# A change to a kernel

A Trainium2 kernel in Tile. Each change is traced through the code before it is run; then its result is given, and at the end why.

## The inputs

From the reference program:

~~~python
D_MODEL = 1024
BATCH = 1
SEQ = 1024
DEPTH = 1
SSM_HEADS = 16
SSM_HEAD_DIM = 64
SSM_WIDTH = SSM_HEADS * SSM_HEAD_DIM
SSM_GROUPS = 2
SSM_STATE = 128
CONV_WIDTH = 4
CHUNK = 128
CONV_DIM = SSM_WIDTH + 2 * SSM_GROUPS * SSM_STATE
ATT_HEADS = 16
ATT_HEAD_DIM = 64
ATT_WIDTH = ATT_HEADS * ATT_HEAD_DIM
Q_BLOCK = 128
MIX_WIDTH = SSM_WIDTH + ATT_WIDTH
D_FF = 4 * D_MODEL
SPLITS = [SSM_WIDTH,
          SSM_WIDTH + CONV_DIM,
          SSM_WIDTH + CONV_DIM + SSM_HEADS,
          SSM_WIDTH + CONV_DIM + SSM_HEADS + ATT_WIDTH,
          SSM_WIDTH + CONV_DIM + SSM_HEADS + 2 * ATT_WIDTH,
          SSM_WIDTH + CONV_DIM + SSM_HEADS + 3 * ATT_WIDTH]
IN_COLS = SPLITS[-1] + ATT_HEADS
DEEPNORM_ALPHA = (2.0 * DEPTH) ** 0.25
DEEPNORM_BETA = (8.0 * DEPTH) ** -0.25
LN_EPS = 1e-5
RMS_EPS = 1e-5
kernel_name = "hymba_ssd_fox_deepnorm_adaln"
_drawn_inputs = setup_inputs
def setup_inputs(seed: int = 0) -> dict:
    key = jax.random.key(seed)
    ks = jax.random.split(key, 24)
    f32 = jnp.float32
    nrm = lambda k, shape, s: jax.random.normal(k, shape, f32) * s
    dt0 = jnp.exp(jax.random.uniform(ks[6], (DEPTH, SSM_HEADS), f32,
                                     np.log(1e-3).astype(np.float32), np.log(1e-1).astype(np.float32)))
    return {
        "x": nrm(ks[0], (BATCH, SEQ, D_MODEL), 1.0),
        "c": nrm(ks[1], (BATCH, D_MODEL), 1.0),
        "w_ada": nrm(ks[2], (DEPTH, D_MODEL, 6 * D_MODEL), 0.5 * D_MODEL ** -0.5),
        "b_ada": nrm(ks[3], (DEPTH, 6 * D_MODEL), 0.01),
        "w_in": nrm(ks[4], (DEPTH, D_MODEL, IN_COLS), D_MODEL ** -0.5),
        "conv_w": nrm(ks[5], (DEPTH, CONV_WIDTH, CONV_DIM), CONV_WIDTH ** -0.5),
        "conv_b": nrm(ks[7], (DEPTH, CONV_DIM), 0.01),
        "dt_bias": dt0 + jnp.log(-jnp.expm1(-dt0)),
        "a_log": jnp.log(jax.random.uniform(ks[8], (DEPTH, SSM_HEADS), f32, 1.0, 16.0)),
        "d_skip": 1.0 + nrm(ks[9], (DEPTH, SSM_HEADS), 0.1),
        "ssm_norm_w": 1.0 + nrm(ks[10], (DEPTH, SSM_WIDTH), 0.05),
        "f_bias": jax.random.uniform(ks[11], (DEPTH, ATT_HEADS), f32, 1.0, 4.0),
        "attn_norm_w": 1.0 + nrm(ks[12], (DEPTH, ATT_WIDTH), 0.05),
        "w_out": nrm(ks[13], (DEPTH, MIX_WIDTH, D_MODEL), DEEPNORM_BETA * MIX_WIDTH ** -0.5),
        "ln1_g": 1.0 + nrm(ks[14], (DEPTH, D_MODEL), 0.05),
        "ln1_b": nrm(ks[15], (DEPTH, D_MODEL), 0.01),
        "w_ff_in": nrm(ks[16], (DEPTH, D_MODEL, D_FF), D_MODEL ** -0.5),
        "w_ff_out": nrm(ks[17], (DEPTH, D_FF, D_MODEL), DEEPNORM_BETA * D_FF ** -0.5),
        "ln2_g": 1.0 + nrm(ks[18], (DEPTH, D_MODEL), 0.05),
        "ln2_b": nrm(ks[19], (DEPTH, D_MODEL), 0.01),
    }
def setup_inputs(seed=0):
    import zlib
    import numpy as np
    out = dict(_drawn_inputs(seed))
    spreads = {}
    factors = {'b_ada': 3.593,
     'conv_b': 8.0,
     'ssm_norm_w': 3.402,
     'attn_norm_w': 3.369,
     'ln1_b': 5.587,
     'ln2_b': 5.694}
    for name, (base, spread) in spreads.items():
        noise = np.random.default_rng([zlib.crc32(name.encode()), seed]).standard_normal(out[name].shape)
        drawn = base * np.exp(spread * noise) if base else spread * noise
        out[name] = __import__('jax').numpy.asarray(drawn.astype(out[name].dtype))
    for name, factor in factors.items():
        out[name] = (out[name] * factor).astype(out[name].dtype)
    return out
~~~

## The kernel

This version passes the check below. Parts that the changes do not touch are left out, as marked.

~~~python
from contextlib import ExitStack, contextmanager
import concourse.bass as bass
import concourse.tile as tile
from concourse import mybir
from concourse.masks import make_identity
from concourse._compat import with_exitstack
F32 = mybir.dt.float32
F32R = mybir.dt.float32r
BF16 = mybir.dt.bfloat16
AF = mybir.ActivationFunctionType
ALU = mybir.AluOpType
PSUM = bass.MemoryType.PSUM
DRAM = bass.MemoryType.DRAM
P = 128
D = 1024
T = 1024
KT = D // P
TB = T // P
NH = 16
NPAIR = 8
NF = 32
ALPHA = 2.0 ** 0.25
LN_EPS = 1e-5
RMS_EPS = 1e-5
NEG = -1.0e30
TAPS = None
@with_exitstack
def layer_kernel(ctx, tc, x, xT, cols, rows3, w_ada, b_ada, w_in, w_dtf, w_out, ln_rows, w1, w2, out):
    nc = tc.nc
    def tap(name, t):
        if TAPS is not None and name in TAPS:
            shape = list(t.shape)
            o = nc.dram_tensor(f"tap_{name}", shape, F32, kind="ExternalOutput").ap()
            nc.sync.dma_start(out=o, in_=t)
    cst = ctx.enter_context(tc.tile_pool(name="cst", bufs=1))
    sb = ctx.enter_context(tc.tile_pool(name="sb", bufs=1))
    sm = ctx.enter_context(tc.tile_pool(name="sm", bufs=4))
    ps = ctx.enter_context(tc.tile_pool(name="ps", bufs=1, space=PSUM))
    dr = ctx.enter_context(tc.tile_pool(name="dr", bufs=1, space=DRAM))
    SLOTS = {"hx": 8, "qk": 8, "v": 4, "w": 3, "raw": 2, "P": 5, "pt": 4, "cum": 2, "misc": 3, "ex": 3}
    def T4(tag, name, dt=F32, shape=(P, 1024)):
        return sb.tile(list(shape), dt, name=name, tag=tag, bufs=SLOTS[tag])
    def R4(tag, name, shape=(P, 1024)):
        return T4(tag, name, F32R, shape)
    PB = {"mm": 1, "S": 2, "t": 2, "o": 1}
    def PT(tag, name, shape=(P, 512), dt=F32):
        return ps.tile(list(shape), dt, name=name, tag=tag, bufs=PB[tag])
    def mm(o, l, r, start, stop):
        nc.tensor.matmul(o, l, r, start=start, stop=stop)
    def load(o, i):
        return nc.sync.dma_start(out=o, in_=i)
    store = load
    @contextmanager
    def after(ins):
        with tc.issue_after(ins.ins):
            yield
    def split(raw, hi, lo, hi_eng="pool", scale=None, lo_eng="dve"):
        if scale is None:
            if hi_eng == "pool":
                nc.gpsimd.tensor_scalar(hi, raw, 1.0, 1.0, op0=ALU.mult, op1=ALU.mult)
            elif hi_eng == "act":
                nc.scalar.copy(hi, raw)
            else:
                nc.vector.tensor_copy(hi, raw)
            eng = nc.vector if lo_eng == "dve" else nc.gpsimd
            eng.tensor_tensor(lo, raw, hi.bitcast(F32), op=ALU.subtract)
        else:
            nc.scalar.activation(hi, raw, AF.Copy, scale=scale)
            nc.vector.scalar_tensor_tensor(lo, raw, scale, hi.bitcast(F32), op0=ALU.mult, op1=ALU.subtract)
    identf = cst.tile([P, P], F32, name="identf")
    make_identity(nc, identf)
    identb = cst.tile([P, P], BF16, name="identb")
    nc.vector.tensor_copy(identb, identf)
    ones = cst.tile([P, P], F32, name="ones")
    nc.vector.memset(ones, 1.0)
    tri = cst.tile([P, P], F32, name="tri")
    nc.gpsimd.affine_select(tri, ones, pattern=[[1, P]], compare_op=ALU.is_ge, fill=0.0, base=0,
                            channel_multiplier=-1)
    maskf = cst.tile([P, P], F32, name="maskf")
# ... lines 80 to 82 left out
    maskb = cst.tile([P, P], BF16, name="maskb")
    nc.vector.tensor_copy(maskb, maskf)
    mhalf = cst.tile([P, 8], F32, name="mhalf")
    nc.vector.memset(mhalf, -0.5)
    sgn = cst.tile([P, 32], F32, name="sgn")
    nc.vector.memset(sgn[:, :16], 1.0)
    nc.vector.memset(sgn[:, 16:], -1.0)
    col = cst.tile([P, 156], F32, name="col")
# ... lines 91 to 97 left out
    c_act = cst.tile([P, KT], F32, name="c_act")
    nc.scalar.activation(c_act, col[:, 0:8], AF.Silu)
    SH1, SC1, G1, SH2, SC2, G2 = range(6)
    mod_t = cst.tile([P, 6, KT], F32, name="mod_t")
    def ada_sum(sec, j, tag, name):
        raw = T4(tag, "raw_ada", shape=(P, KT, P))
        load(raw, w_ada[sec * 8 + j])
        nc.gpsimd.tensor_tensor(raw, raw, c_act.unsqueeze(2).broadcast_to([P, KT, P]), op=ALU.mult)
        red = sb.tile([P, P], F32, name="ada_red", tag="q2", bufs=4)
        nc.vector.tensor_reduce(red, raw.rearrange("p k c -> p c k"), axis=mybir.AxisListType.X, op=ALU.add)
        return red
    hT = []
    marks = {}
    ADA_TAGS = ["P"] * 5 + ["pt"] * 4 + ["cum"] * 2 + ["P"] * 5
    HI_DVE = 5
    PE_ADA = 2
    def h_tile(j):
# ... lines 115 to 129 left out
        t = sb.tile([P, 2, T], F32R, name="h_hl", tag="hx", bufs=SLOTS["hx"])
# ... lines 131 to 134 left out
    def ada_rest(sec, j):
# ... lines 136 to 138 left out
        if sec in (G1, G2):
            mm(pst, ones, red, True, True)
            if j == 0:
                gsum[sec] = dr.tile([P, 1024], F32, name=f"grow{sec}")
            g = sb.tile([P, P], F32, name="ada_g", tag="q2", bufs=4)
# ... lines 144 to 150 left out
    def ada_some(n):
        for g in pend:
            next(g, None)
        pend.clear()
        for _ in range(min(n, len(rest))):
            g = ada_rest(*rest.pop(0))
            next(g)
            pend.append(g)
    def w_prep(src, hi_eng="pool", tag="w"):
        raw = T4("raw", "raw_w", shape=(P, KT, P))
        ld = load(raw, src)
        w = []
        for kh in range(2):
            t = R4(tag, "w_hl", (P, 2, 4, P))
            split(raw[:, kh * 4:kh * 4 + 4, :], t[:, 0], t[:, 1], hi_eng)
            w.append(t)
        return w, ld
    def wk_(w, k):
        return w[k // 4][:, 0, k % 4, :], w[k // 4][:, 1, k % 4, :]
    def proj(w, half, M=P, o=None, tag="mm", ks=range(KT)):
        if o is None:
            o = PT(tag, "mm_ps")
        ts = slice(half * 512, half * 512 + 512)
        for k in ks:
            whi, wlo = wk_(w, k)
            mm(o[:M], whi, hT[k][0][:, ts], k == 0, False)
            mm(o[:M], whi, hT[k][1][:, ts], False, False)
            mm(o[:M], wlo, hT[k][0][:, ts], False, k == KT - 1)
        return o
    h_tile(0)
    dtf_w = T4("misc", "dtf_w", shape=(P, KT, 32))
    load(dtf_w, w_dtf)
    dtf_t = R4("misc", "dtf_hl", (P, 2, KT, 32))
    split(dtf_w, dtf_t[:, 0], dtf_t[:, 1], "dve")
    ZI, XI, QI, KI, VI = 0, 8, 20, 28, 36
    w_first = [w_prep(w_in[XI + 8], "dve")[0]]
    for j in range(1, KT):
        h_tile(j)
    row3 = cst.tile([P, 48], F32, name="row3")
    load(row3, rows3.partition_broadcast(P))
    dtfb = row3[:, 0:32]
    alog = row3[:, 32:48]
    dtf_raw = T4("misc", "dtf_raw")
    for half in range(2):
        o = proj([dtf_t[:, :, 0:4, :], dtf_t[:, :, 4:8, :]], half, 32, tag=("mm", "o")[half])
        nc.vector.tensor_copy(dtf_raw[:32, half * 512:half * 512 + 512], o[:32])
    tp = PT("t", "t_ps", (P, 8, 32))
    for b in range(TB):
        nc.tensor.transpose(tp[:, b, :], dtf_raw[:32, b * P:(b + 1) * P], identf[:32, :32])
    dtn = cst.tile([P, 8, 32], F32, name="dtn")
    nc.vector.tensor_tensor(dtn, tp, dtfb.unsqueeze(1).broadcast_to([P, 8, 32]), op=ALU.add)
    nc.vector.tensor_tensor(dtn, dtn, sgn.unsqueeze(1).broadcast_to([P, 8, 32]), op=ALU.mult)
    wk = T4("misc", "wk", shape=(P, 4, 256))
    u, s_, s2, q_ = (wk[:, i, :] for i in range(4))
    av = dtn.rearrange("p a b -> p (a b)")
# ... lines 206 to 216 left out
    nc.vector.scalar_tensor_tensor(av, q_, 2.0, u, op0=ALU.mult, op1=ALU.add)
    an = cst.tile([P, 16], F32, name="an")
    nc.scalar.activation(an, alog, AF.Exp)
    al = cst.tile([P, 8, 32], F32, name="al")
    nc.vector.tensor_scalar(an, an, -1.0, None, op0=ALU.mult)
    nc.vector.tensor_tensor(al[:, :, :16], dtn[:, :, :16], an.unsqueeze(1).broadcast_to([P, 8, 16]), op=ALU.mult)
    nc.vector.tensor_copy(al[:, :, 16:], dtn[:, :, 16:])
    cst_ps = PT("t", "cs_ps", (P, 2, 8, 32))
    csp, ttp = cst_ps[:, 0], cst_ps[:, 1]
    for o, w in ((csp, tri), (ttp, ones)):
        mm(o.rearrange("p a b -> p (a b)"), w, al.rearrange("p a b -> p (a b)"), True, True)
    cs = cst.tile([P, 8, 32], F32, name="cs")
    tot = cst.tile([P, 8, 32], F32, name="tot")
    nc.vector.tensor_copy(tot, ttp)
    nc.vector.tensor_copy(cs, csp)
    dte = cst.tile([P, 8, 16], F32, name="dte")
    nc.vector.tensor_tensor(dte, tot[:, :, :16], cs[:, :, :16], op=ALU.subtract)
    nc.scalar.activation(dte, dte, AF.Exp)
    etot = cst.tile([P, 8, 16], F32, name="etot")
    nc.scalar.activation(etot, tot[:, :, :16], AF.Exp)
    rowd = dr.tile([32, T], F32, name="rowd")
    def row_form(first):
        rows = T4("misc", "rows")
        for hb in range(2):
            rp = PT("t", "r_ps")
            for b in range(4):
                nc.tensor.transpose(rp[:16, b * P:(b + 1) * P], cs[:, hb * 4 + b, first:first + 16], identf)
            nc.vector.tensor_copy(rows[:16, hb * 512:hb * 512 + 512], rp[:16])
        load(rowd[first:first + 16, :], rows[:16])
    row_form(0)
    def forget_rows():
        off = cst.tile([P, 8, 16], F32, name="off")
        nc.vector.tensor_copy(off[:, 0, :], tot[:, 0, 16:])
        for b in range(1, 7):
            nc.vector.tensor_tensor(off[:, b, :], off[:, b - 1, :], tot[:, b, 16:], op=ALU.add)
        nc.vector.tensor_tensor(cs[:, 1:, 16:], cs[:, 1:, 16:], off[:, 0:7, :], op=ALU.add)
        row_form(16)
# ... lines 254 to 273 left out
    def z_tile(i):
        w, _ = w_prep(w_in[ZI + i])
        z = T4("qk", "z_s")
        for half in range(2):
            o = proj(w, half, tag="t")
            nc.scalar.activation(z[:, half * 512:half * 512 + 512], o, AF.Silu)
        return z
    persist = ["P", "P", "P", "P", "P", "pt"]
    CT, BN, CBM = [], [], []
    def group_prep(g):
        wb = w_first[0] if g == 0 else None
        bT = conv_tile(8 + g, "qk", "qk", wb, PT("S", "b_ps", (P, 1024)) if g == 0 else None)
        cT = conv_tile(10 + g, "qk", persist[3 * g], None, PT("S", "c_ps", (P, 1024)) if g == 0 else None)
# ... lines 287 to 295 left out
        nc.vector.tensor_tensor(cbm, cbp, tri.unsqueeze(1).broadcast_to([P, 8, P]), op=ALU.mult)
# ... lines 297 to 299 left out
    yd = dr.tile([16, P, T], F32, name="yd")
# ... lines 301 to 346 left out
    FR_AT = 0
# ... lines 348 to 350 left out
    xz = [(conv_tile(0, "qk", "qk", w_x), z_tile(0))]
    for p in range(NPAIR - 1):
        wn = w_prep(w_in[XI + p + 1])[0]
        ssd(p, *xz[p])
        xz.append((conv_tile(p + 1, "qk", "qk", wn), z_tile(p + 1)))
# ... lines 356 to 360 left out
    def qkv(p, st):
        ws = [w_prep(w_in[QI + p])]
        yield
        for n, idx, scale in (("q", KI + p, 0.125), ("k", VI + p, 1.0), ("v", None, None)):
# ... lines 365 to 372 left out
            for half in range(2):
# ... lines 374 to 378 left out
                if idx is not None:
                    e = sm.tile([P, 512], F32, name="qk_e", tag="o_half", bufs=2)
# ... lines 381 to 400 left out
    def probs(st, h, g, cum):
# ... lines 402 to 404 left out
        for i in range(2):
            tb = 2 * g + i
            W = (tb + 1) * P
# ... lines 408 to 423 left out
            m = sm.tile([P, 4], F32, name="m", tag="m", bufs=6)
# ... lines 425 to 432 left out
    def swap(st, h, g):
        q1 = st["q"][h]
        t0 = 2 * g * P
        q2 = sb.tile([P, 256], F32R, name="q2", tag="q2", bufs=4)
        store(q2[0:64, :].bitcast(F32), q1[64:128, t0:t0 + 256].bitcast(F32))
        store(q2[64:128, :].bitcast(F32), q1[0:64, t0:t0 + 256].bitcast(F32))
        st.setdefault("q2", {})[h, g] = q2
# ... lines 440 to 459 left out
    def finish(p, g, o, yT):
        gs = slice(g * 256, g * 256 + 256)
        for h in range(2):
            mine = slice(h * 64, h * 64 + 64)
            other = slice(64 - h * 64, 128 - h * 64)
            ot = sm.tile([P, 256], F32, name="o_half", tag="o_2", bufs=2)
# ... lines 466 to 473 left out
    def mod_row(sec, tag, name):
        g = T4(tag, name)
        bb = T4("v", "b_row")
        load(g, gsum[sec])
        load(bb, b_ada[sec * 1024:(sec + 1) * 1024].unsqueeze(0).broadcast_to([P, 1024]))
        nc.vector.scalar_tensor_tensor(g, g, 1.0, bb, op0=ALU.add, op1=ALU.add)
        return g
    def row(i, tag, name):
        r = T4(tag, name) if tag != "hx" else sb.tile([P, 1024], F32, name=name, tag="hx", bufs=SLOTS["hx"])
        load(r, ln_rows[i:i + 1, :].broadcast_to([P, 1024]))
        return r
    def wout_prep(k, tag):
        raw = T4("raw", "raw_o")
        load(raw, w_out[k * P:(k + 1) * P, :])
        if tag == "hx":
            t = sb.tile([P, 2, 1024], F32R, name="wo_hl", tag="hx", bufs=SLOTS["hx"])
# ... lines 490 to 499 left out
    def y_block(part, tb, rtag):
        raw = T4(rtag, "y_raw", shape=(P, KT, P))
# ... lines 502 to 509 left out
        red = sb.tile([P, P], F32, name="sq_red", tag="q2", bufs=4)
        nc.vector.tensor_reduce(red, raw.rearrange("p k t -> p t k"), axis=mybir.AxisListType.X, op=ALU.add)
        return [parts, red]
    def y_rms(y):
        o = PT("S" if "last" in marks else "t", "rms_ps", (P, 2))
        mm(o[:, 0:1], y[1], ones[:, 0:1], True, True)
        r = sm.tile([P, 2], F32, name="r_rms", tag="r_rms", bufs=4)
        nc.vector.tensor_scalar(r[:, 0:1], o[:, 0:1], 1.0 / 1024.0, RMS_EPS, op0=ALU.mult, op1=ALU.add)
        nc.gpsimd.tensor_tensor(r[:, 1:2], r[:, 0:1], mhalf[:, 0:1], op=ALU.pow)
        y[1] = r[:, 1:2]
    def out_mm(o, y, wo, half, ks):
        ds = slice(half * 512, half * 512 + 512)
        for k in ks:
            yhi, ylo = y[0][k // 4][:, 0, k % 4, :], y[0][k // 4][:, 1, k % 4, :]
            mm(o, yhi, wo[k][0][:, ds], k == 0, False)
            mm(o, yhi, wo[k][1][:, ds], False, False)
            mm(o, ylo, wo[k][0][:, ds], False, k == KT - 1)
    u0d = dr.tile([TB, P, D], F32, name="u0d")
# ... lines 528 to 533 left out
        for tb in range(TB):
# ... lines 535 to 562 left out
    PIECES = {p: (0, 3, 1, 3) for p in range(NPAIR)}
    PIECES[6] = (2, 2, 3, 1)
    PIECES[7] = (0, 1, 2, 3)
    WO_STEP = 3
    Y1_AT = 5
    SSD_AT = 3
    QK_DONE = 13
    Q_DONE = 9
    part1 = {}
    sts = [dict() for _ in range(NPAIR)]
    for i, _ in enumerate(qkv(0, sts[0])):
# ... lines 574 to 579 left out
    def start(unit):
        p, g, h = unit
        if g == 0 and h == 0:
            for hh in range(2):
                cum = T4("cum", "cumrow")
                marks["cum"] = load(cum, rowd[16 + 2 * p + hh:17 + 2 * p + hh, :].broadcast_to([P, T]))
                cums[hh] = cum
            ys[p] = T4("misc", "y_attT")
        return probs(sts[p], h, g, cums[h])
    done = {}
    def fills():
        for p in range(1, NPAIR):
            done[p] = 0
            for _ in qkv(p, sts[p]):
                done[p] += 1
                yield
            done[p] = 99
        yield from out_ssm(part1)
    fill = fills()
    def fill_to(p, count):
        while done.get(p, 0) < count:
            next(fill)
# ... lines 602 to 604 left out
    ops = None
# ... lines 606 to 614 left out
        for _ in range(PIECES[p][g]):
# ... lines 616 to 626 left out
    g2t = cst.tile([P, 8], F32, name="g2t")
    b2t = cst.tile([P, 8], F32, name="b2t")
# ... lines 629 to 631 left out
    def norm(u, o=None, act=False):
        st = sm.tile([P, 2, 6], F32, name="bn", tag="bn", bufs=2)
        mv = sm.tile([P, 4], F32, name="mv", tag="mv", bufs=2)
        for i in range(2):
            ds = slice(i * 512, i * 512 + 512)
            if o is not None:
                nc.vector.tensor_tensor(u[:, ds], u[:, ds], o[i], op=ALU.add)
            nc.vector.bn_stats(st[:, i, :], u[:, ds])
        nc.vector.bn_aggr(mv[:, 0:2], st)
        nc.vector.tensor_scalar(mv[:, 2:3], mv[:, 1:2], LN_EPS, None, op0=ALU.add)
        nc.gpsimd.tensor_tensor(mv[:, 3:4], mv[:, 2:3], mhalf[:, 0:1], op=ALU.pow)
        if act is None:
            return mv
        if act:
            nc.vector.scalar_tensor_tensor(mv[:, 2:3], mv[:, 0:1], -1.0, mv[:, 3:4], op0=ALU.mult, op1=ALU.mult)
            nc.scalar.activation(u, u, AF.Identity, bias=mv[:, 2:3], scale=mv[:, 3:4])
        else:
            nc.vector.tensor_scalar(u, u, mv[:, 0:1], mv[:, 3:4], op0=ALU.subtract, op1=ALU.mult)
    for _ in fill:
        pass
    wo = part1["wo"]
    g1row = mod_row(G1, "v", "g1row")
    x2d = dr.tile([TB, P, D], F32, name="x2d")
    def add(eng, o, a, b):
        eng.tensor_tensor(o, a, b, op=ALU.add)
    def sub(eng, o, a, b):
        eng.tensor_tensor(o, a, b, op=ALU.subtract)
    def HX(name, dt=F32, shape=(P, 4, 512)):
        return sb.tile(list(shape), dt, name=name, tag="hx", bufs=SLOTS["hx"])
    hb_hl = {o: [HX("h2_hl", F32R, (P, 2, 2, 512)) for _ in range(2)] for o in (1, 2, 3)}
    hf = [HX("h2_f") for _ in range(2)]
    t2f = [T4("ex", "h2_t2", shape=(P, 2, 512)) for _ in range(2)]
    t3f = [T4(tag, "h2_t3", shape=(P, 2, 512)) for tag in ("ex", "P")]
    def to_h2(tb, u):
        js = slice(tb % 4 * P, (tb % 4 + 1) * P)
        eng = nc.vector if tb == TB - 1 else nc.gpsimd
        hts = []
        for hb in range(2):
            tp = PT("S", "t_ps")
            for b in range(4):
                k = hb * 4 + b
                nc.tensor.transpose(tp[:, b * P:(b + 1) * P], u[:, k * P:(k + 1) * P], identf)
            if tb < 4:
                ht = hf[hb][:, :, js]
            else:
                ht = sm.tile([P, 4, P], F32, name="h2_t", tag="o_half", bufs=2)
            for b in range(4):
                k = hb * 4 + b
                nc.scalar.activation(ht[:, b, :], tp[:, b * P:(b + 1) * P], AF.Identity, bias=b2t[:, k:k + 1],
                                     scale=g2t[:, k:k + 1])
            hts.append(ht)
            o = (1, 2)[hb] if tb < 4 else (None, 3)[hb]
            if o:
                for i in range(2):
                    t = hb_hl[o][i]
                    split(ht[:, 2 * i:2 * i + 2, :], t[:, :, 0, js], t[:, :, 1, js], "act")
        if tb >= 4:
            b12, b22 = hts
            for i in range(2):
                ks = slice(2 * i, 2 * i + 2)
                t1, t4 = hf[0][:, ks, js], hf[1][:, ks, js]
                sub(eng, t1, b12[:, ks, :], t1)
                sub(eng, t3f[i][:, :, js], b22[:, ks, :], b12[:, ks, :])
                sub(eng, t2f[i][:, :, js], b22[:, ks, :], t1)
                sub(eng, t4, t4, t2f[i][:, :, js])
        store(x2d[tb], u)
    y = part1["y"]
    y_rms(y)
    before = None
    for tb in range(TB):
        ynext = y_block(1, tb + 1, "cum") if tb + 1 < TB else None
        u = T4("misc", "u1")
        load(u, u0d[tb])
        xt = T4("raw", "x_t")
        load(xt, x[tb * P:(tb + 1) * P, :])
        for half in range(2):
            ds = slice(half * 512, half * 512 + 512)
            o = PT(("mm", "o", "t", "t")[(2 * tb + half) % 4], "mm_ps")
            out_mm(o, y, wo, half, range(KT))
            if half == 1 and ynext is not None:
                y_rms(ynext)
            nc.vector.scalar_tensor_tensor(u[:, ds], o, y[1], u[:, ds], op0=ALU.mult, op1=ALU.add)
            nc.gpsimd.tensor_tensor(u[:, ds], u[:, ds], g1row[:, ds], op=ALU.mult)
            nc.vector.scalar_tensor_tensor(u[:, ds], xt[:, ds], ALPHA, u[:, ds], op0=ALU.mult, op1=ALU.add)
        norm(u)
        if before is not None:
            to_h2(*before)
        before = (tb, u)
        y = ynext
    to_h2(*before)
    NP = NF // 2
    NS = NP - 2
    DOUBLES = (2, 2, 2, 1)
    adr = [dr.tile([7, P, 2, 512], F32, name=f"ad{i}") for i in range(NS // 2)]
    adl = dr.tile([4, P, 1024], F32, name="adl")
    def hop(o, k):
        t = hb_hl[o]
        if len(t) == 2:
            return t[k // 2][:, k % 2, 0, :], t[k // 2][:, k % 2, 1, :]
        return t[k][:, 0, :], t[k][:, 1, :]
    def h_split(o, src, tags):
        hb_hl[o] = []
        for k in range(4):
            t = R4(tags[k], "h2_s", (P, 2, 512))
            split(src(k), t[:, 0, :], t[:, 1, :], "act")
            hb_hl[o].append(t)
    optags = ["P", "P", "v", "P", "w", "P", "v", "P"]
    opn = [0]
    def w1_ops(n):
        tag = ("raw", "cum")[n % 2]
        r = []
        for i in range(2):
            t = T4(tag, "raw_w", shape=(P, KT, P))
            with after(marks["y", 1, 7]):
                load(t, w1[2 * n + i])
            r.append(t)
        a11, a12, a21, a22 = r[0][:, 0:4, :], r[0][:, 4:8, :], r[1][:, 0:4, :], r[1][:, 4:8, :]
        def op(src):
            t = R4(optags[opn[0] % len(optags)], "w_op", (P, 2, 4, P))
            opn[0] += 1
            split(src, t[:, 0], t[:, 1], "act")
            return t
        yield 1, op(a11)
        yield 2, op(a12)
        s3 = sm.tile([P, 4, P], F32, name="w_s3", tag="o_half", bufs=2)
        sub(nc.gpsimd, s3, a11, a21)
        add(nc.gpsimd, a21, a21, a22)
        sub(nc.gpsimd, a11, a21, a11)
        sub(nc.gpsimd, a12, a12, a11)
        yield 5, op(a21)
        yield 6, op(a11)
        yield 4, op(a22)
        yield 7, op(s3)
        yield 3, op(a12)
    class Pair:
        def __init__(self, n):
            self.n = n
            self.w = w1_ops(n)
            if n % 2:
                xy, zv = PT("S", "f_ps", (P, 1024)), PT("S", "f_ps", (P, 1024))
                self.bank = {"X": xy[:, :512], "Y": xy[:, 512:], "Z": zv[:, :512], "V": zv[:, 512:]}
            else:
                self.bank = {b: PT(t, "f_ps") for b, t in zip("XYZV", ("mm", "o", "t", "t"))}
            self.e = [T4("ex", "f_e", shape=(P, 2, 512)) for _ in range(2)]
            self.c = HX("a_c")
            self.s = None
        def product(self, bank, first, last):
            o = self.bank[bank]
            i, w = next(self.w)
            for k in range(4):
                bhi, blo = hop(i, k)
                whi, wlo = w[:, 0, k, :], w[:, 1, k, :]
                for m, (l, r) in enumerate(((whi, bhi), (whi, blo), (wlo, bhi))):
                    nc.tensor.matmul(o, l, r, start=first and k == 0 and m == 0, stop=last and k == 3 and m == 2,
                                     skip_group_check=True)
        def run(self, steps):
            bank, (e0, e1), c = self.bank, self.e, self.c
            p1, p5, u2, u3 = e0[:, 0, :], e0[:, 1, :], e1[:, 0, :], e1[:, 1, :]
            def square(i):
                nc.vector.scalar_tensor_tensor(c[:, i, :], c[:, i, :], 0.0, c[:, i, :], op0=ALU.max, op1=ALU.mult)
            for st in steps:
                if st == 1:
                    self.product("X", True, False)
                    nc.scalar.copy(p1, bank["X"])
                elif st == 2:
                    self.product("Y", True, True)
                    add(nc.vector, c[:, 0, :], bank["Y"], p1)
                    square(0)
                elif st == 5:
                    self.product("Z", True, False)
                    nc.scalar.copy(p5, bank["Z"])
                elif st == 6:
                    self.product("X", False, False)
                    nc.scalar.copy(u2, bank["X"])
                elif st == 4:
                    self.product("V", True, True)
                elif st == 7:
                    self.product("X", False, True)
                    nc.scalar.copy(u3, bank["X"])
                    add(nc.vector, c[:, 1, :], bank["V"], u3)
                    square(1)
                    add(nc.vector, c[:, 2, :], p5, u3)
                    square(2)
                elif st == 3:
                    self.product("Z", False, True)
                    add(nc.vector, c[:, 3, :], bank["Z"], u2)
                    square(3)
                    self.out()
        def out(self):
            n, c = self.n, self.c
            if n >= NS:
                f = 2 * (n - NS)
                for i, (ff, th) in enumerate(((0, 0), (1, 0), (1, 1), (0, 1))):
                    store(adl[f + ff, :, th * 512:th * 512 + 512], c[:, i, :])
                return
            ad, at = adr[n // 2], n % 2
            store(ad[0:3, :, at, :].rearrange("o p c -> p o c"), c[:, 0:3, :])
            s, t = (T4("misc", "a_s", shape=(P, 2, 512)) for _ in range(2))
            a11, a12, a22, a21 = (c[:, i, :] for i in range(4))
            add(nc.gpsimd, s[:, 0, :], a21, a22)
            sub(nc.gpsimd, s[:, 1, :], s[:, 0, :], a11)
            store(ad[3:5, :, at, :].rearrange("o p c -> p o c"), s)
            sub(nc.gpsimd, t[:, 0, :], a11, a21)
            sub(nc.gpsimd, t[:, 1, :], a12, s[:, 1, :])
            store(ad[5:7, :, at, :].rearrange("o p c -> p o c"), t)
    ORDER = (1, 2, 5, 6, 4, 7, 3)
    first = [Pair(0), Pair(1)]
    for p in first:
        p.run(ORDER[:2])
    h_split(5, lambda k: hf[0][:, k, :], ["qk"] * 4)
    h_split(6, lambda k: t2f[k // 2][:, k % 2, :], ["qk"] * 4)
    h_split(4, lambda k: hf[1][:, k, :], ["v", "v", "w", "w"])
    h_split(7, lambda k: t3f[k // 2][:, k % 2, :], ["pt"] * 4)
    for p in first:
        p.run(ORDER[2:])
    for n in range(2, NP):
        Pair(n).run(ORDER)
    AD = {1: 0, 2: 1, 4: 2, 5: 3, 6: 4, 7: 5, 3: 6}
    wtags = ["raw", "raw", "cum", "cum", "ex", "ex", "ex", "w", "w", "w"]
    wn = [0]
    w2r = w2.rearrange("(n i p) d -> p i n d", i=2, p=P)
    def w2_double(d):
        r = {}
        for key, i, h in ((11, 0, 0), (22, 1, 1), (21, 1, 0), (12, 0, 1)):
            t = T4(wtags[wn[0] % len(wtags)], "raw_w2", shape=(P, 2, 512))
            wn[0] += 1
            with after(marks["y", 1, 7]):
                load(t, w2r[:, i, 2 * d:2 * d + 2, h * 512:h * 512 + 512])
            r[key] = t
        return r
    def pieces(r):
        yield 1, r[11]
        yield 3, r[22]
        yield 2, r[21]
        sub(nc.gpsimd, r[11], r[12], r[11])
        sub(nc.gpsimd, r[12], r[22], r[12])
        sub(nc.gpsimd, r[22], r[22], r[11])
        yield 6, r[22]
        yield 7, r[12]
        yield 5, r[11]
        sub(nc.gpsimd, r[21], r[21], r[22])
        yield 4, r[21]
    Q = {}
    atags = ["pt", "P"]
    d0 = 0
    for gi, gd in enumerate(DOUBLES):
        last = gi == len(DOUBLES) - 1
        ds_ = range(d0, d0 + gd)
        d0 += gd
        its = [pieces(w2_double(d)) for d in ds_]
        for step in range(7):
            ops = []
            for d, it in zip(ds_, its):
                i, src = next(it)
                bhl = [R4("qk", "w2_op", (P, 2, 512)) for _ in range(2)]
                split(src, bhl[0], bhl[1], "act")
                al_ = T4("v", "a_ld", shape=(P, 2, 512))
                load(al_, adr[d][AD[i]])
                ahl = [R4(t, "a_op", (P, 2, 512)) for t in atags]
                split(al_, ahl[0], ahl[1], "act")
                ops.append((ahl, bhl))
            if gi == 0:
                Q[i] = HX("q_acc")
            for jj in range(2):
                o = PT("S", "s_ps", (P, 1024))
                for h in range(2):
                    js = slice((2 * jj + h) * P, (2 * jj + h + 1) * P)
                    oh = o[:, h * 512:h * 512 + 512]
                    todo = [(l, r) for ahl, bhl in ops for n in range(2)
                            for l, r in ((ahl[0][:, n, js], bhl[0][:, n, :]), (ahl[0][:, n, js], bhl[1][:, n, :]),
                                         (ahl[1][:, n, js], bhl[0][:, n, :]))]
                    for m, (l, r) in enumerate(todo):
                        mm(oh, l, r, m == 0, m == len(todo) - 1)
                q = Q[i][:, 2 * jj:2 * jj + 2, :].rearrange("p j c -> p (j c)")
                if gi == 0:
                    nc.scalar.copy(q, o)
                else:
                    add(nc.vector, q, q, o)
            if last:
                if i == 2:
                    add(nc.vector, Q[2], Q[2], Q[1])
                elif i == 6:
                    add(nc.vector, Q[6], Q[6], Q[1])
                elif i == 7:
                    add(nc.vector, Q[7], Q[7], Q[6])
                elif i == 5:
                    add(nc.vector, Q[3], Q[3], Q[6])
                    add(nc.vector, Q[3], Q[3], Q[5])
                    add(nc.vector, Q[5], Q[5], Q[7])
                elif i == 4:
                    add(nc.vector, Q[4], Q[4], Q[7])
        if gi == 0:
            with after(marks["y", 1, 7]):
                ln1g = row(0, "misc", "ln1g")
                ln1b = row(1, "misc", "ln1b")
            nc.gpsimd.tensor_scalar(ln1g, ln1g, ALPHA, 1.0, op0=ALU.mult, op1=ALU.mult)
            nc.gpsimd.tensor_scalar(ln1b, ln1b, ALPHA, 1.0, op0=ALU.mult, op1=ALU.mult)
            resd = dr.tile([TB, P, D], F32, name="resd")
            for tb in range(TB):
                x2 = T4("misc", "x2")
                load(x2, x2d[tb])
                nc.gpsimd.tensor_tensor(x2, x2, ln1g, op=ALU.mult)
                nc.gpsimd.tensor_tensor(x2, x2, ln1b, op=ALU.add)
                store(resd[tb], x2)
        if gi == 2:
            with after(marks["y", 1, 7]):
                g2row = mod_row(G2, "misc", "g2row")
                ln2g = row(2, "misc", "ln2g")
                ln2b = row(3, "misc", "ln2b")
    fa, fw = [], []
    for i in range(4):
        al_ = T4("v", "a_ld")
        load(al_, adl[i])
        ahl = [R4(t, "a_op") for t in atags]
        split(al_, ahl[0], ahl[1], "act")
        fa.append(ahl)
        f = 2 * NS + i
        rw = T4(wtags[i], "raw_w2")
        with after(marks["y", 1, 7]):
            load(rw, w2[f * P:(f + 1) * P, :])
        nc.gpsimd.tensor_tensor(rw, rw, g2row, op=ALU.mult)
        whl = [R4("qk", "w2_op") for _ in range(2)]
        split(rw, whl[0], whl[1], "act")
        fw.append(whl)
    def norm2(us, oh):
        st = sm.tile([P, 2, 6], F32, name="bn", tag="bn", bufs=2)
        mv = sm.tile([P, 4], F32, name="mv", tag="mv", bufs=2)
        for i in range(2):
            add(nc.vector, us[i], us[i], oh[i])
            nc.vector.bn_stats(st[:, i, :], us[i])
        nc.vector.bn_aggr(mv[:, 0:2], st)
        nc.vector.tensor_scalar(mv[:, 2:3], mv[:, 1:2], LN_EPS, None, op0=ALU.add)
        nc.gpsimd.tensor_tensor(mv[:, 3:4], mv[:, 2:3], mhalf[:, 0:1], op=ALU.pow)
        return mv
    for tb in range(TB):
        us = [Q[i][:, tb % 4, :] for i in ((2, 3) if tb < 4 else (4, 5))]
        rs = T4(("w", "ex")[tb % 2], "res")
        with after(marks["y", 1, 7]):
            load(rs, resd[tb])
        for h, u in enumerate(us):
            ds = slice(h * 512, h * 512 + 512)
            nc.gpsimd.tensor_tensor(u, u, g2row[:, ds], op=ALU.mult)
            add(nc.gpsimd, u, u, rs[:, ds])
    for tb in range(TB):
        ts = slice(tb * P, (tb + 1) * P)
        us = [Q[i][:, tb % 4, :] for i in ((2, 3) if tb < 4 else (4, 5))]
        last = tb == TB - 1
        oh = [PT("S", "s_ps"), PT("S", "s_ps")]
        for half in range(2):
            ds = slice(half * 512, half * 512 + 512)
            for i in range(4):
                mm(oh[half], fa[i][0][:, ts], fw[i][0][:, ds], i == 0, False)
                mm(oh[half], fa[i][0][:, ts], fw[i][1][:, ds], False, False)
                mm(oh[half], fa[i][1][:, ts], fw[i][0][:, ds], False, i == 3)
        mv = norm2(us, oh)
        if not last:
            nc.vector.scalar_tensor_tensor(mv[:, 2:3], mv[:, 0:1], -1.0, mv[:, 3:4], op0=ALU.mult, op1=ALU.mult)
        for h, u in enumerate(us):
            ds = slice(h * 512, h * 512 + 512)
            if last:
                nc.vector.scalar_tensor_tensor(u, u, mv[:, 0:1], ln2g[:, ds], op0=ALU.subtract, op1=ALU.mult)
                nc.vector.scalar_tensor_tensor(u, u, mv[:, 3:4], ln2b[:, ds], op0=ALU.mult, op1=ALU.add)
            else:
                eng = (nc.gpsimd, nc.vector)[h]
                nc.scalar.activation(u, u, AF.Identity, bias=mv[:, 2:3], scale=mv[:, 3:4])
                eng.tensor_tensor(u, u, ln2g[:, ds], op=ALU.mult)
                eng.tensor_tensor(u, u, ln2b[:, ds], op=ALU.add)
            store(out[ts, ds], u)
_OUTS = [((1024, 1024), "float32")]
def prepare(inputs):
    import numpy as np
    n = {k: np.asarray(v) for k, v in inputs.items()}
    cc = np.ascontiguousarray
    def cols(w, first, count):
        return w[:, first:first + count * 128].reshape(8, 128, count, 128).transpose(2, 1, 0, 3)
    x = n["x"][0]
    w_in = n["w_in"][0]
    zc, xb, dtc, qc = 0, 1024, 2560, 2576
    fc = qc + 3 * 1024
    order = np.concatenate([cols(w_in, zc, 8), cols(w_in, xb, 12), cols(w_in, qc, 24)], axis=0)
    w_dtf = np.concatenate([w_in[:, dtc:dtc + 16], w_in[:, fc:fc + 16]], axis=1)
    t8 = lambda v: v.reshape(-1, 128).T
    return {
        "x": cc(x),
# ... lines 1016 to 1030 left out
def kernel(**inputs):
# ... lines 1032 to 1036 left out
    for name, a in laid.items():
        arrays[f"in_{name}_dram"] = a
        args.append(nc.dram_tensor(f"in_{name}_dram", a.shape, mybir.dt.from_np(a.dtype), kind="ExternalInput").ap())
    for i, (shape, dtype) in enumerate(_OUTS):
        args.append(nc.dram_tensor(f"out_{i}_dram", shape, F32, kind="ExternalOutput").ap())
# ... lines 1042 to 1046 left out
~~~

## The check

Each version is built for the chip and then run in the instruction-level simulator with its race detector on. The run must end, and the outputs must be finite and agree with the reference within bounds. A version can fail by a data race, a semaphore race, a deadlock, NaN or inf, wrong values, a read of memory that it has not written, or a refusal by the build. The simulator fills memory that was never written with NaN and refuses most reads of bytes that still belong to an earlier tile. Tile gives a tile its slot at its first write; tiles of one tag take their slots in the order in which the code first writes them, while other ready work may be reordered; a deadlock over slots is found when the kernel is built.

## Change 1, to the kernel above

~~~diff
--- before.py
+++ after.py
@@ -37,7 +37,7 @@
     sm = ctx.enter_context(tc.tile_pool(name="sm", bufs=4))
     ps = ctx.enter_context(tc.tile_pool(name="ps", bufs=1, space=PSUM))
     dr = ctx.enter_context(tc.tile_pool(name="dr", bufs=1, space=DRAM))
-    SLOTS = {"hx": 8, "qk": 8, "v": 4, "w": 3, "raw": 2, "P": 5, "pt": 4, "cum": 2, "misc": 3, "ex": 3}
+    SLOTS = {"hx": 8, "qk": 8, "v": 4, "w": 3, "raw": 2, "P": 5, "pt": 4, "cum": 2, "misc": 3, "ex": 2}
     def T4(tag, name, dt=F32, shape=(P, 1024)):
         return sb.tile(list(shape), dt, name=name, tag=tag, bufs=SLOTS[tag])
     def R4(tag, name, shape=(P, 1024)):
@@ -217,7 +217,7 @@
     nc.vector.scalar_tensor_tensor(av, q_, 2.0, u, op0=ALU.mult, op1=ALU.add)
     an = cst.tile([P, 16], F32, name="an")
     nc.scalar.activation(an, alog, AF.Exp)
-    al = cst.tile([P, 8, 32], F32, name="al")
+    al = T4("misc", "al", shape=(P, 8, 32))
     nc.vector.tensor_scalar(an, an, -1.0, None, op0=ALU.mult)
     nc.vector.tensor_tensor(al[:, :, :16], dtn[:, :, :16], an.unsqueeze(1).broadcast_to([P, 8, 16]), op=ALU.mult)
     nc.vector.tensor_copy(al[:, :, 16:], dtn[:, :, 16:])
@@ -660,11 +660,10 @@
         return sb.tile(list(shape), dt, name=name, tag="hx", bufs=SLOTS["hx"])
     hb_hl = {o: [HX("h2_hl", F32R, (P, 2, 2, 512)) for _ in range(2)] for o in (1, 2, 3)}
     hf = [HX("h2_f") for _ in range(2)]
-    t2f = [T4("ex", "h2_t2", shape=(P, 2, 512)) for _ in range(2)]
-    t3f = [T4(tag, "h2_t3", shape=(P, 2, 512)) for tag in ("ex", "P")]
+    t2f, t3f = (T4("ex", n, shape=(P, 4, 512)) for n in ("h2_t2", "h2_t3"))
     def to_h2(tb, u):
         js = slice(tb % 4 * P, (tb % 4 + 1) * P)
-        eng = nc.vector if tb == TB - 1 else nc.gpsimd
+        eng = nc.vector if tb >= TB - 2 else nc.gpsimd
         hts = []
         for hb in range(2):
             tp = PT("S", "t_ps")
@@ -687,13 +686,11 @@
                     split(ht[:, 2 * i:2 * i + 2, :], t[:, :, 0, js], t[:, :, 1, js], "act")
         if tb >= 4:
             b12, b22 = hts
-            for i in range(2):
-                ks = slice(2 * i, 2 * i + 2)
-                t1, t4 = hf[0][:, ks, js], hf[1][:, ks, js]
-                sub(eng, t1, b12[:, ks, :], t1)
-                sub(eng, t3f[i][:, :, js], b22[:, ks, :], b12[:, ks, :])
-                sub(eng, t2f[i][:, :, js], b22[:, ks, :], t1)
-                sub(eng, t4, t4, t2f[i][:, :, js])
+            t1, t4 = hf[0][:, :, js], hf[1][:, :, js]
+            sub(eng, t1, b12, t1)
+            sub(eng, t3f[:, :, js], b22, b12)
+            sub(eng, t2f[:, :, js], b22, t1)
+            sub(eng, t4, t4, t2f[:, :, js])
         store(x2d[tb], u)
     y = part1["y"]
     y_rms(y)
@@ -711,14 +708,13 @@
             if half == 1 and ynext is not None:
                 y_rms(ynext)
             nc.vector.scalar_tensor_tensor(u[:, ds], o, y[1], u[:, ds], op0=ALU.mult, op1=ALU.add)
-            nc.gpsimd.tensor_tensor(u[:, ds], u[:, ds], g1row[:, ds], op=ALU.mult)
+            (nc.vector if tb == TB - 1 else nc.gpsimd).tensor_tensor(u[:, ds], u[:, ds], g1row[:, ds], op=ALU.mult)
             nc.vector.scalar_tensor_tensor(u[:, ds], xt[:, ds], ALPHA, u[:, ds], op0=ALU.mult, op1=ALU.add)
         norm(u)
         if before is not None:
             to_h2(*before)
         before = (tb, u)
         y = ynext
-    to_h2(*before)
     NP = NF // 2
     NS = NP - 2
     DOUBLES = (2, 2, 2, 1)
@@ -738,10 +734,10 @@
     optags = ["P", "P", "v", "P", "w", "P", "v", "P"]
     opn = [0]
     def w1_ops(n):
-        tag = ("raw", "cum")[n % 2]
+        tags = ("v", "w") if n == 0 else (("raw", "cum")[n % 2],) * 2
         r = []
         for i in range(2):
-            t = T4(tag, "raw_w", shape=(P, KT, P))
+            t = T4(tags[i], "raw_w", shape=(P, KT, P))
             with after(marks["y", 1, 7]):
                 load(t, w1[2 * n + i])
             r.append(t)
@@ -767,12 +763,15 @@
         def __init__(self, n):
             self.n = n
             self.w = w1_ops(n)
-            if n % 2:
+            if n < 2:
+                zv = None
+                self.bank = {b: PT(t, "f_ps") for b, t in zip("XY", (("mm", "o"), ("t", "t"))[n])}
+            elif n % 2 == (n < 7):
                 xy, zv = PT("S", "f_ps", (P, 1024)), PT("S", "f_ps", (P, 1024))
                 self.bank = {"X": xy[:, :512], "Y": xy[:, 512:], "Z": zv[:, :512], "V": zv[:, 512:]}
             else:
                 self.bank = {b: PT(t, "f_ps") for b, t in zip("XYZV", ("mm", "o", "t", "t"))}
-            self.e = [T4("ex", "f_e", shape=(P, 2, 512)) for _ in range(2)]
+            self.e = T4("ex", "f_e", shape=(P, 4, 512))
             self.c = HX("a_c")
             self.s = None
         def product(self, bank, first, last):
@@ -785,8 +784,8 @@
                     nc.tensor.matmul(o, l, r, start=first and k == 0 and m == 0, stop=last and k == 3 and m == 2,
                                      skip_group_check=True)
         def run(self, steps):
-            bank, (e0, e1), c = self.bank, self.e, self.c
-            p1, p5, u2, u3 = e0[:, 0, :], e0[:, 1, :], e1[:, 0, :], e1[:, 1, :]
+            bank, c = self.bank, self.c
+            p1, p5, u2, u3 = (self.e[:, i, :] for i in range(4))
             def square(i):
                 nc.vector.scalar_tensor_tensor(c[:, i, :], c[:, i, :], 0.0, c[:, i, :], op0=ALU.max, op1=ALU.mult)
             for st in steps:
@@ -838,47 +837,62 @@
     first = [Pair(0), Pair(1)]
     for p in first:
         p.run(ORDER[:2])
+    to_h2(*before)
+    for p in first:
+        zv = PT("S", "f_ps", (P, 1024))
+        p.bank.update(Z=zv[:, :512], V=zv[:, 512:])
     h_split(5, lambda k: hf[0][:, k, :], ["qk"] * 4)
-    h_split(6, lambda k: t2f[k // 2][:, k % 2, :], ["qk"] * 4)
+    h_split(6, lambda k: t2f[:, k, :], ["qk"] * 4)
     h_split(4, lambda k: hf[1][:, k, :], ["v", "v", "w", "w"])
-    h_split(7, lambda k: t3f[k // 2][:, k % 2, :], ["pt"] * 4)
+    h_split(7, lambda k: t3f[:, k, :], ["pt"] * 4)
     for p in first:
         p.run(ORDER[2:])
     for n in range(2, NP):
         Pair(n).run(ORDER)
     AD = {1: 0, 2: 1, 4: 2, 5: 3, 6: 4, 7: 5, 3: 6}
-    wtags = ["raw", "raw", "cum", "cum", "ex", "ex", "ex", "w", "w", "w"]
+    wtags = ["raw", "raw", "cum", "cum", "w", "w", "w"]
     wn = [0]
     w2r = w2.rearrange("(n i p) d -> p i n d", i=2, p=P)
-    def w2_double(d):
+    def w2_double(d, gate):
         r = {}
-        for key, i, h in ((11, 0, 0), (22, 1, 1), (21, 1, 0), (12, 0, 1)):
-            t = T4(wtags[wn[0] % len(wtags)], "raw_w2", shape=(P, 2, 512))
-            wn[0] += 1
+        for key, i, h in ((11, 0, 0), (21, 1, 0), (22, 1, 1), (12, 0, 1)):
+            if key == 12:
+                t = T4("ex", "raw_w2", shape=(P, 2, 512))
+            else:
+                t = T4(wtags[wn[0] % len(wtags)], "raw_w2", shape=(P, 2, 512))
+                wn[0] += 1
             with after(marks["y", 1, 7]):
                 load(t, w2r[:, i, 2 * d:2 * d + 2, h * 512:h * 512 + 512])
+            if gate:
+                g = g2row[:, h * 512:h * 512 + 512].unsqueeze(1).broadcast_to([P, 2, 512])
+                nc.gpsimd.tensor_tensor(t, t, g, op=ALU.mult)
             r[key] = t
         return r
     def pieces(r):
         yield 1, r[11]
+        yield 2, r[21]
+        t2 = HX("w2_t2", F32, (P, 2, 512))
+        sub(nc.gpsimd, r[11], r[12], r[11])
+        sub(nc.gpsimd, t2, r[22], r[11])
+        yield 6, t2
+        yield 5, r[11]
+        sub(nc.gpsimd, r[12], r[22], r[12])
+        yield 7, r[12]
         yield 3, r[22]
-        yield 2, r[21]
-        sub(nc.gpsimd, r[11], r[12], r[11])
-        sub(nc.gpsimd, r[12], r[22], r[12])
-        sub(nc.gpsimd, r[22], r[22], r[11])
-        yield 6, r[22]
-        yield 7, r[12]
-        yield 5, r[11]
-        sub(nc.gpsimd, r[21], r[21], r[22])
+        sub(nc.gpsimd, r[21], r[21], t2)
         yield 4, r[21]
-    Q = {}
+    DEST = {1: 11, 2: 11, 6: 12, 5: 22, 7: 22, 3: 12, 4: 21}
+    C = {}
+    resd = dr.tile([4, P, 4, 512], F32, name="resd")
+    QUAD = (11, 12, 21, 22)
     atags = ["pt", "P"]
     d0 = 0
     for gi, gd in enumerate(DOUBLES):
         last = gi == len(DOUBLES) - 1
         ds_ = range(d0, d0 + gd)
         d0 += gd
-        its = [pieces(w2_double(d)) for d in ds_]
+        its = [pieces(w2_double(d, last)) for d in ds_]
+        xb = [PT("S", "s_ps", (P, 1024)) for _ in range(2)]
         for step in range(7):
             ops = []
             for d, it in zip(ds_, its):
@@ -890,54 +904,56 @@
                 ahl = [R4(t, "a_op", (P, 2, 512)) for t in atags]
                 split(al_, ahl[0], ahl[1], "act")
                 ops.append((ahl, bhl))
-            if gi == 0:
-                Q[i] = HX("q_acc")
-            for jj in range(2):
-                o = PT("S", "s_ps", (P, 1024))
-                for h in range(2):
-                    js = slice((2 * jj + h) * P, (2 * jj + h + 1) * P)
-                    oh = o[:, h * 512:h * 512 + 512]
-                    todo = [(l, r) for ahl, bhl in ops for n in range(2)
-                            for l, r in ((ahl[0][:, n, js], bhl[0][:, n, :]), (ahl[0][:, n, js], bhl[1][:, n, :]),
-                                         (ahl[1][:, n, js], bhl[0][:, n, :]))]
-                    for m, (l, r) in enumerate(todo):
-                        mm(oh, l, r, m == 0, m == len(todo) - 1)
-                q = Q[i][:, 2 * jj:2 * jj + 2, :].rearrange("p j c -> p (j c)")
-                if gi == 0:
-                    nc.scalar.copy(q, o)
+            if i in (2, 5):
+                yb = [PT(t, "y_ps") for t in ("mm", "o", "t", "t")]
+            q = DEST[i]
+            new = q not in C
+            if new:
+                C[q] = HX("c_acc")
+            for j in range(4):
+                js = slice(j * P, (j + 1) * P)
+                x = i in (1, 6, 7, 4)
+                oh = xb[j // 2][:, j % 2 * 512:j % 2 * 512 + 512] if x else yb[j]
+                todo = [(l, r) for ahl, bhl in ops for n in range(2)
+                        for l, r in ((ahl[0][:, n, js], bhl[0][:, n, :]), (ahl[0][:, n, js], bhl[1][:, n, :]),
+                                     (ahl[1][:, n, js], bhl[0][:, n, :]))]
+                for m, (l, r) in enumerate(todo):
+                    nc.tensor.matmul(oh, l, r, start=m == 0 and i in (1, 2, 5), stop=m == len(todo) - 1 and i in (4, 2, 3),
+                                     skip_group_check=True)
+                if x and j % 2 == 0:
+                    continue
+                src = xb[j // 2] if x else yb[j]
+                c = C[q][:, j - 1:j + 1, :].rearrange("p j c -> p (j c)") if x else C[q][:, j, :]
+                if new:
+                    nc.scalar.copy(c, src)
                 else:
-                    add(nc.vector, q, q, o)
-            if last:
-                if i == 2:
-                    add(nc.vector, Q[2], Q[2], Q[1])
-                elif i == 6:
-                    add(nc.vector, Q[6], Q[6], Q[1])
-                elif i == 7:
-                    add(nc.vector, Q[7], Q[7], Q[6])
-                elif i == 5:
-                    add(nc.vector, Q[3], Q[3], Q[6])
-                    add(nc.vector, Q[3], Q[3], Q[5])
-                    add(nc.vector, Q[5], Q[5], Q[7])
-                elif i == 4:
-                    add(nc.vector, Q[4], Q[4], Q[7])
+                    add(nc.vector, c, c, src)
         if gi == 0:
             with after(marks["y", 1, 7]):
                 ln1g = row(0, "misc", "ln1g")
                 ln1b = row(1, "misc", "ln1b")
             nc.gpsimd.tensor_scalar(ln1g, ln1g, ALPHA, 1.0, op0=ALU.mult, op1=ALU.mult)
             nc.gpsimd.tensor_scalar(ln1b, ln1b, ALPHA, 1.0, op0=ALU.mult, op1=ALU.mult)
-            resd = dr.tile([TB, P, D], F32, name="resd")
             for tb in range(TB):
                 x2 = T4("misc", "x2")
                 load(x2, x2d[tb])
                 nc.gpsimd.tensor_tensor(x2, x2, ln1g, op=ALU.mult)
                 nc.gpsimd.tensor_tensor(x2, x2, ln1b, op=ALU.add)
-                store(resd[tb], x2)
-        if gi == 2:
+                for h in range(2):
+                    store(resd[tb // 4 * 2 + h, :, tb % 4, :], x2[:, h * 512:h * 512 + 512])
+        if gi == len(DOUBLES) - 3:
             with after(marks["y", 1, 7]):
                 g2row = mod_row(G2, "misc", "g2row")
                 ln2g = row(2, "misc", "ln2g")
                 ln2b = row(3, "misc", "ln2b")
+        if gi == len(DOUBLES) - 2:
+            for q in (11, 22, 12, 21):
+                h = q % 10 - 1
+                rs = HX("res")
+                load(rs, resd[QUAD.index(q)])
+                g = g2row[:, h * 512:h * 512 + 512].unsqueeze(1).broadcast_to([P, 4, 512])
+                nc.gpsimd.tensor_tensor(C[q], C[q], g, op=ALU.mult)
+                add(nc.gpsimd, C[q], C[q], rs)
     fa, fw = [], []
     for i in range(4):
         al_ = T4("v", "a_ld")
@@ -946,7 +962,8 @@
         split(al_, ahl[0], ahl[1], "act")
         fa.append(ahl)
         f = 2 * NS + i
-        rw = T4(wtags[i], "raw_w2")
+        rw = T4(wtags[wn[0] % len(wtags)], "raw_w2")
+        wn[0] += 1
         with after(marks["y", 1, 7]):
             load(rw, w2[f * P:(f + 1) * P, :])
         nc.gpsimd.tensor_tensor(rw, rw, g2row, op=ALU.mult)
@@ -964,17 +981,8 @@
         nc.gpsimd.tensor_tensor(mv[:, 3:4], mv[:, 2:3], mhalf[:, 0:1], op=ALU.pow)
         return mv
     for tb in range(TB):
-        us = [Q[i][:, tb % 4, :] for i in ((2, 3) if tb < 4 else (4, 5))]
-        rs = T4(("w", "ex")[tb % 2], "res")
-        with after(marks["y", 1, 7]):
-            load(rs, resd[tb])
-        for h, u in enumerate(us):
-            ds = slice(h * 512, h * 512 + 512)
-            nc.gpsimd.tensor_tensor(u, u, g2row[:, ds], op=ALU.mult)
-            add(nc.gpsimd, u, u, rs[:, ds])
-    for tb in range(TB):
         ts = slice(tb * P, (tb + 1) * P)
-        us = [Q[i][:, tb % 4, :] for i in ((2, 3) if tb < 4 else (4, 5))]
+        us = [C[q][:, tb % 4, :] for q in ((11, 12) if tb < 4 else (21, 22))]
         last = tb == TB - 1
         oh = [PT("S", "s_ps"), PT("S", "s_ps")]
         for half in range(2):
~~~

### Trace

1. Hunks, in order.
 - `SLOTS["ex"]` 3 to 2.
 - `al` moves from `cst` to tag `misc`.
 - `t2f`, `t3f` become two (P,4,512) tiles, both in `ex`.
 - `to_h2` uses DVE for tb 6 and 7, with whole-width subtractions.
 - The `g1row` multiply at tb 7 goes to DVE, and `to_h2(*before)` leaves the end of the block loop.
 - `w1_ops(0)` loads its two raw tiles into `v` and `w`, not `raw`.
 - `Pair` 0 and 1 take only X and Y at first, from `mm`,`o` and `t`,`t`. The parity of the bank choice flips from n = 7. `f_e` becomes one 8 KiB tile.
 - `to_h2(*before)` now follows steps 1 and 2 of the first pairs. Z and V then come from `S`.
 - `h_split` 6 and 7 index the new tiles.
 - `w2_double`, `pieces`, `DEST`, `C`, `xb`, `yb`: the down projection accumulates across steps in PSUM, with `w2_t2` and `c_acc` in `hx` and the fourth raw tile in `ex`.
 - `resd` gets a new layout. The residual and gate are applied in the DOUBLES loop, and the final loop reads `C`.

2. Space. The `sb` pool after the change, in KiB: hx 64, qk 32, v 16, w 12, raw 8, P 20, pt 16, cum 8, misc 12, ex 2 x 8 = 16, q2 4. That makes 208 KiB = 212992 bytes. The printed `cst` tiles without `al` come to about 8512 bytes. The printed `sm` tags come to about 6656: o_half 4096, o_2 2048, m 192, r_rms 128, bn 128, mv 64. The sum is 228160, and 224 KiB is 229376. The same count for the passing code is 225088, so the allocator already admits more than 208 KiB. The margin is at most 1216 bytes, less whatever the omitted lines allocate. It fits on the printed lines, but the total cannot be completed.

3. `al` in `misc`, 3 slots. First writes: `dtf_w`, `dtf_hl`, `dtf_raw`, `wk`, `al`, `rows`. `wk` takes the slot of `dtf_w`, read last by its split. `al` takes the slot of `dtf_hl`, read last by `proj`. `rows` takes the slot of `dtf_raw`, read last by the transposes into `tp`. None of those readers needs a later tile of the tag, so the move resolves on the printed lines.

4. `ex`, 2 slots. `t3f` and `t2f` are first written at tb 4 and fill both. Does Pair 0's `nc.scalar.copy(p1, bank["X"])` hang, since it first-writes `f_e` before `h_split(6)` and `h_split(7)` release them? Only that copy and its dependants wait. The `to_h2(7)` subtractions and the h_split copies need `qk` and `pt` slots and `S` banks, none of which depend on `f_e`, and ready work may pass. After `h_split(6)` one slot frees for Pair 0, and after `h_split(7)` the other frees for Pair 1. No cycle here. The cost is a delay.

5. `hx`, 8 slots at that point: hb_hl 1, 2, 3 hold six and `hf` two. `a_c` of Pair 0 waits for `hf[0]` (`h_split(5)`), and that of Pair 1 for `hf[1]` (`h_split(4)`). Step 1's copy and the Y products do not touch `c`. `h_split(4)` must therefore be able to complete. It writes tags `["v", "v", "w", "w"]`, so `v` and `w` come next.

6. First writes in `v` and `w` from Pair 0 on. `w1_ops` is a generator, so its loads are traced at the first `next(self.w)`, in `p.run(ORDER[:2])`, ahead of every `h_split`.
 - Pair 0 step 1: `tags = ("v", "w")`, so r[0] goes to `v` and r[1] to `w`. Op 0 is in P.
 - Pair 0 step 2: op 1 in P.
 - Pair 1 steps 1 and 2: raws in `cum`, op 2 in `v`, op 3 in P.
 - `h_split(4)`: two tiles in `v`, two in `w`.
 - Pair 0 step 5: `yield 5, op(a21)` with `opn[0]` = 4, and `optags[4]` is `"w"`.
 - Pair 0 step 6: op 5 in P. Step 4: op 6 in `v`. Step 7: op 7 in P. Step 3: op 8 in P.

7. Tag `v`, 4 slots: r[0], op 2, h4[0], h4[1]. `g1row` is released by the tb 7 multiply. Op 6 takes op 2's slot once Pair 1's step 1 product has read it. That product needs only `hop(1)` and bank X of Pair 1, both available. `v` closes without trouble.

8. Tag `w`, `SLOTS["w"]` = 3. Who holds each slot when op 4 makes its first write?
 - r[1] of Pair 0, holding a21 and a22.
 - h4[2] and h4[3], from `h_split(4)`.
 
 That is three of three, and op 4 is a fourth tile. One of the three must be released first.

9. Can r[1] be released? Its accessors are the load, `sub(nc.gpsimd, s3, a11, a21)`, `add(nc.gpsimd, a21, a21, a22)`, `sub(nc.gpsimd, a11, a21, a11)`, the split of a21 and the split of a22. The split of a21 is op 4 itself: `split(src, t[:, 0], t[:, 1], "act")` with src = a21 starts with `nc.scalar.copy(hi, raw)`, which reads r[1] and writes the new `w` tile. The copy needs a slot before it can run, and r[1] stays live until the copy and the following `lo` subtraction have read it. So r[1] cannot supply op 4's slot.

10. Can h4[2] or h4[3] be released? `hop(4)` returns `t[k]` for k = 0..3, and every pair's step 4 runs `self.product("V", True, True)` over k = 2 and 3, up to Pair 15. Each tile must outlive all of those products. Between them, later pairs call `op` with tag `w` again: opn 12, 20 and so on, and those first writes come after op 4's in the tag's order. Pair 2's ops begin at opn 14, so its seven include opn 20. Its step 4 and all later ones thus sit behind a `w` tile queued after op 4. Neither h4 tile can be released while op 4 waits.

11. Could op 4 be placed before h4[2] or h4[3], since r[1] is loaded early and a21 is ready early? Tiles of one tag are first written in code order, and `h_split(4)` precedes `p.run(ORDER[2:])` in the code. An early op 4 is ruled out. Does an earlier `w` tile matter? It could only add holders. In the passing code r[1] was in `raw`, so `w` carried h4[2], h4[3] and one rotating op: exactly three. The change adds a fourth that the rotating op must read.

12. Remaining places, briefly. Pairs 0 and 1 take Z and V from one two-bank `S` tile each, after the `t_ps` tiles of tb 7. The `t_ps` readers are activations into `o_half`, which is free, so that drains. In the down projection, step order is 1, 2, 6, 5, 7, 3, 4. X starts at i = 1 and stops at i = 4, and Y starts at 2 and again at 5. The second `yb` set is allocated at 5, and i = 3 continues it. The starts cover a bank each. The Trainium skill's PSUM page says a start clears bits over the whole 2 KiB bank in the written quadrants, and each j owns its own 512-column bank, so no group's bits are cleared by another. With A = r11, t1 = r12 - r11 and t2 = r22 - t1, the source operands are the same as before. `g2row` is made at gi 1, before the gated loads at gi 3.

13. Weighing. Steps 8 to 11 give a closed wait independent of timing: op 4 waits for a `w` slot, r[1] waits for op 4's read, and the two h4 tiles wait for products behind op 4. The space margin of step 2 is thin but points to a fit. The slot cycle would be met when the kernel is built and scheduled, before any value is computed. The forecast is a deadlock over the slots of tag `w`.

Verdict before the run: it deadlocks (chance of passing: 6 in 100).

### Result

The version deadlocked.

~~~text
DeadlockException: Deadlock detected!
Tile w_op_10030 (needed by I-10031, InstTensorCopy from kernel.py::62) is waiting for a slot of tag 'w' of pool 'sb' (bufs=3); all of that tag's slots are held by h2_s_10007, h2_s_10010, raw_w_9874.
Tile raw_w_10646 (needed by I-10647, InstDMACopy from kernel.py::51) is waiting for a slot of tag 'cum' of pool 'sb' (bufs=2); all of that tag's slots are held by raw_w_10366, raw_w_10368.
Tile w_s3_10403 (needed by I-10404, InstTensorTensor from kernel.py::658) is waiting for a slot of tag 'o_half' of pool 'sm' (bufs=2); all of that tag's slots are held by w_s3_10123, w_s3_10264.
Tile f_e_10225 (needed by I-10246, InstTensorCopy from kernel.py::794) is waiting for a slot of tag 'ex' of pool 'sb' (bufs=2); all of that tag's slots are held by f_e_9866, f_e_9870.
Tile w_op_10386 (needed by I-10387, InstTensorCopy from kernel.py::62) is waiting for a slot of tag 'v' of pool 'sb' (bufs=4); all of that tag's slots are held by h2_s_10001, h2_s_10004, w_op_10062, w_op_10301.
Tile f_ps_10224 (needed by I-10304, InstMatmult from kernel.py::784) is waiting for a slot of tag 't' of pool 'ps' (bufs=2); all of that tag's slots are held by f_ps_10223, f_ps_9868.
Tile raw_w_10509 (needed by I-10510, InstDMACopy from kernel.py::51) is waiting for a slot of tag 'raw' of pool 'sb' (bufs=2); all of that tag's slots are held by raw_w_10227, raw_w_10507.
Tile w_op_10316 (needed by I-10317, InstTensorCopy from kernel.py::62) is waiting for a slot of tag 'P' of pool 'sb' (bufs=5); all of that tag's slots are held by w_op_10097, w_op_10128, w_op_10160, w_op_10195, w_op_10285.
If the tiles on a line above must be live at the same time, raise bufs= for their tag or give some of them another tag.
  line 1050, in kernel: with tile.TileContext(nc, schedule_with_timeline_sim=True) as tc:
~~~

## Trying a fix

Steps 8 to 11 found this: `w_op_10030` is op 4, and the three slots of tag `w` are held by `h2_s_10007`, `h2_s_10010` and `raw_w_9874`. A repair can take r[1] out of `w`; `raw` can rotate it and keeps its load early.

~~~diff
--- before.py
+++ after.py
@@ -735,5 +735,5 @@
     opn = [0]
     def w1_ops(n):
-        tags = ("v", "w") if n == 0 else (("raw", "cum")[n % 2],) * 2
+        tags = ("v", "raw") if n == 0 else (("raw", "cum")[n % 2],) * 2
         r = []
         for i in range(2):
~~~

Tag `w` then carries two h4 tiles and one rotating op. In `raw`, r[1] follows the two last `x_t` tiles, and Pair 2's second raw waits only for Pair 0's splits. Tag sizes stay, so space is unchanged. The other lines of the message appear to queue behind op 4. The down projection's slots count out on the printed lines, with `hx` at most eight, but it has not yet been run; that and the omitted allocations are the risk. Chance of passing: 82 in 100.

The patched version passed the check.

The run confirms that taking r[1] out of `w` removes the cycle and that no second fault stops the check; nothing was run on a chip. The patch cures the fault. It gives up r[1]'s separate tag: Pair 2's second raw now needs a `raw` slot after it. "waits only for Pair 0's splits" is false: three `nc.gpsimd` operations also read r[1]. Another tag for op 4, in `optags`, is an alternative.

## Why change 1 failed

The deciding rule comes from the slot rules: a tile holds its slot until the last of its accessors has finished, and first writes of one tag follow code order. A tile whose last readers include the writer of a later tile of the same tag cannot supply that writer's slot. In the passing kernel Pair 0's raw tiles were in `raw`, which left one `w` slot for the rotating operand.

On a chip. The build stops while the instructions are being ordered, so no program exists and nothing reaches a chip.

The trace in hindsight. The cause was right. Steps 8, 9 and 11 hold, and so does the conclusion of step 10.

Step 10 argues wrongly in one place: "Its step 4 and all later ones thus sit behind a `w` tile". Pair 2's step 4 is opn 18, tag `v`, and opn 20 is its last step, 3, so opn 20 does not hold it back. Pair 2's step 4 is held all the same, by its PSUM bank. The `t` line has `f_ps_10224` waiting while `f_ps_9868` is held, which by its number is Pair 1's X, and Pair 1's step 7 on X uses opn 12, tag `w`. Pair 4 is held as well, because opn 20 reads Pair 2's raw tile and Pair 4's raw tiles use the same tag. The `raw` line fits this.

Step 2's total could not be completed because lines are left out. The patched version changes no tile size or slot count and passed, so the space fits, though the run gives no total. It also passed with the down projection as step 12 reads it.

To carry over. When a raw tile moves into a tag that also holds long-lived tiles, count the holders at each later first write in that tag, and check whether the writer, or anything that must wait for it, has yet to read each tile whose slot it would need.
